# A change to a kernel

A Trainium2 kernel in raw Bass. Each change is traced through the code before it is run; then its result is given, and at the end why.

## The inputs

From the reference program:

~~~python
D_MODEL = 1024
BATCH = 1
SEQ = 1024
DEPTH = 1
DEC_BATCH = 8
DEC_SEQ = 1
PAST_LEN = 1024
PAGE_SIZE = 128
D_MIX = D_MODEL
RET_HEADS = 4
RET_DK = 128
RET_DV = 128
RET_QK_WIDTH = RET_HEADS * RET_DK
RET_WIDTH = RET_HEADS * RET_DV
RET_CHUNK = 128
ROPE_BASE = 10000.0
SWA_Q_HEADS = 8
SWA_KV_HEADS = 2
SWA_HD = 64
SWA_GROUP = SWA_Q_HEADS // SWA_KV_HEADS
SWA_WIDTH = SWA_Q_HEADS * SWA_HD
SWA_KV_WIDTH = SWA_KV_HEADS * SWA_HD
WINDOW = 128
SWA_BLOCK = WINDOW
IN_WIDTHS = (RET_QK_WIDTH, RET_QK_WIDTH, RET_WIDTH, RET_WIDTH, SWA_WIDTH, SWA_KV_WIDTH, SWA_KV_WIDTH)
D_IN = sum(IN_WIDTHS)
IN_SPLITS = tuple(int(v) for v in np.cumsum(IN_WIDTHS)[:-1])
PEER_HEADS = 8
PEER_N_KEYS = 128
PEER_N_EXPERTS = PEER_N_KEYS * PEER_N_KEYS
PEER_D_QUERY = 256
PEER_D_HALF = PEER_D_QUERY // 2
PEER_TOPK = 16
PEER_BLOCK = 128
RMS_EPS = 1e-6
kernel_name = "hymba_retention_swa_sink_peer_step"
_drawn_inputs = setup_inputs
def setup_inputs(seed: int = 0) -> dict:
    key = jax.random.key(seed)
    ks = jax.random.split(key, 15)
    f = jnp.float32
    nrm = lambda k, shp, sc: jax.random.normal(k, shp, f) * sc
    return {
        "x_prompt": nrm(ks[0], (BATCH, SEQ, D_MODEL), 1.0),
        "x_sample": nrm(ks[1], (DEC_BATCH, DEC_SEQ, D_MODEL), 1.0),
        "state_ret": nrm(ks[2], (DEC_BATCH, RET_HEADS, RET_DK, RET_DV), 1.0),
        "cache_swa_k": nrm(ks[3], (DEC_BATCH, WINDOW, SWA_KV_HEADS, SWA_HD), 1.0),
        "cache_swa_v": nrm(ks[4], (DEC_BATCH, WINDOW, SWA_KV_HEADS, SWA_HD), 1.0),
        "norm1_g": 1.0 + nrm(ks[5], (D_MODEL,), 0.02),
        "w_in": nrm(ks[6], (D_MODEL, D_IN), D_MODEL ** -0.5),
        "swa_sinks": nrm(ks[7], (SWA_Q_HEADS,), 0.5),
        "w_out": nrm(ks[8], (D_MIX, D_MODEL), D_MIX ** -0.5),
        "norm2_g": 1.0 + nrm(ks[9], (D_MODEL,), 0.02),
        "peer_w_q": nrm(ks[10], (D_MODEL, PEER_HEADS * PEER_D_QUERY), D_MODEL ** -0.5),
        "peer_sub_keys": nrm(ks[11], (PEER_HEADS, 2, PEER_N_KEYS, PEER_D_HALF), PEER_D_HALF ** -0.5),
        "peer_u": nrm(ks[12], (PEER_N_EXPERTS, D_MODEL), D_MODEL ** -0.5),
        "peer_v": nrm(ks[13], (PEER_N_EXPERTS, D_MODEL), PEER_HEADS ** -0.5),
        "final_g": 1.0 + nrm(ks[14], (D_MODEL,), 0.02),
    }
def setup_inputs(seed=0):
    import zlib
    import numpy as np
    out = dict(_drawn_inputs(seed))
    spreads = {}
    factors = {'swa_sinks': 30.469, 'final_g': 8.122}
    for name, (base, spread) in spreads.items():
        noise = np.random.default_rng([zlib.crc32(name.encode()), seed]).standard_normal(out[name].shape)
        drawn = base * np.exp(spread * noise) if base else spread * noise
        out[name] = __import__('jax').numpy.asarray(drawn.astype(out[name].dtype))
    for name, factor in factors.items():
        out[name] = (out[name] * factor).astype(out[name].dtype)
    return out
~~~

## The kernel

This version passes the check below. Parts that the changes do not touch are left out, as marked.

~~~python
from contextlib import ExitStack
import numpy as np
import concourse.bass as bass
from concourse import mybir
F32 = mybir.dt.float32
U32 = mybir.dt.uint32
ALU = mybir.AluOpType
ACT = mybir.ActivationFunctionType
AX = mybir.AxisListType.X
P = 128
D = 1024
KC = D // P
SEQ = 1024
NB = SEQ // P
NS = 8
NTOK = SEQ + NS
SPAD = 32
RH, HD = 4, 128
QH, KVH, SD = 8, 2, 64
GRP = QH // KVH
D_IN = 4 * RH * HD + QH * SD + 2 * KVH * SD
C_Q, C_K, C_V, C_G = 0, 512, 1024, 1536
# ... lines 23 to 26 left out
PH, TK, NK = 8, 16, 128
# ... lines 28 to 31 left out
RING = 8
ROWW = 2 * D
HP = P // 2
# ... lines 35 to 59 left out
S_SCALE = SD ** -0.5
# ... lines 61 to 65 left out
class Steps:
    def __init__(self, eng, sem):
        self.eng, self.sem, self.n = eng, sem, 0
    def did(self, ins):
        self.n += 1
        ins.then_inc(self.sem, 1)
    def sync(self):
        self.eng.wait_ge(self.sem, self.n)
# ... lines 74 to 84 left out
    gap, at = divmod(q - EARLY, HALFWAY - EARLY)
# ... lines 86 to 99 left out
    eng.nop(nofuse=True)
def build(nc, A, out):
    ctx = ExitStack()
    with ctx:
        def sb(name, shape, dt=F32):
            return ctx.enter_context(nc.sbuf_tensor(name, shape, dt))
        def sem(name):
            return ctx.enter_context(nc.semaphore(name))
        ring = sb("ring", [P, RING * ROWW])
        keyw = sb("keyw", [P, KC, NSC])
        wo = sb("wo", [P, KC, D])
        columns = sb("columns", [P, D_IN + 512])
        work = sb("work", [P, 2 * D])
# ... lines 113 to 116 left out
        gfb = sb("gfb", [P, D])
# ... lines 118 to 122 left out
        ident = sb("ident", [P, P])
# ... lines 124 to 134 left out
        qsT, proj = columns[:, 0:512], columns[:, 512:]
        ps = ctx.enter_context(nc.psum_tensor("ps", [P, 8, 512], F32))
        acc = ps[:, 0:2, :].rearrange("p a b -> p (a b)")
        quarter = [ps[g * SPAD:g * SPAD + NS, 0, 0:256] for g in range(4)]
        F = [ps[:, 2 + i, :] for i in range(6)]
        SA, SB = F[5], F[4]
# ... lines 141 to 144 left out
        row_u = [ring[:, r * ROWW:r * ROWW + D] for r in range(RING)]
# ... lines 146 to 149 left out
        at = [0]
# ... lines 151 to 155 left out
        hs1, hs2, fs1, fs2 = cols(1), cols(1), cols(1), cols(1)
        ssum, srec = cols(8), cols(8)
        dot, gel = cols(RING), cols(RING)
# ... lines 159 to 169 left out
        wof = wo[:].rearrange("p k n -> p (k n)")
# ... lines 171 to 174 left out
        part = space(ring[:, RING // 2 * ROWW:RING * ROWW])
        w_resting = [part(KC * LW) for _ in RESTING]
        wbuf.append(ring[:, RING // 2 * ROWW:RING // 2 * ROWW + KC * CW])
        x_spare = [part(D) for _ in range(2)]
        wo_first = by_k(ring[:, RING // 2 * ROWW:RING * ROWW])
        token_places = [h, xlo, xhi, *x_spare]
        place_of, use_of = [0, 1, 2, 3, 4, 1, 2, 3, 4], [1, 1, 1, 1, 1, 2, 2, 2, 2]
        swp = [h, proj]
        part = space(wof)
# ... lines 184 to 188 left out
        part = space(wof)
        xT_late = part(4 * D + KC * SPAD)
        stg_late = [part(LW) for _ in range(STG - 3)] + stg_wide
        w_late = [part(KC * LW) for _ in range(2)]
        part = space(wof)
        projs, ropes = part(D_IN), part(256)
        quarters = wof[:, KC * D - D_IN:]
        sT, ss, sr, pts, osT = part(96), part(64), part(P), part(64), part(32)
        prod = part(512)[0:NS, :]
        kw, vw, kwT = part(D).rearrange("p (s c) -> p s c", s=NS), part(D).rearrange("p (s c) -> p s c", s=NS), part(D)
        late_at = D_IN + 256 + 96 + 64 + P + 64 + 32 + 512
# ... lines 200 to 205 stand in the diff
            return tiles[:, n * D + k * P:n * D + (k + 1) * P]
        def of_sample(tiles, k):
            return tiles[:, 4 * D + k * SPAD:4 * D + (k + 1) * SPAD]
# ... lines 209 to 232 left out
        ld_wo, ld_wo_first = sem("ld_wo"), sem("ld_wo_first")
        ld_xT, ret_taken = sem("ld_xT"), sem("ret_taken")
        keyw_mm, keyw_out = sem("keyw_mm"), sem("keyw_out")
        root_in, root_out = sem("root_in"), sem("root_out")
# ... lines 237 to 251 left out
        mixT_mm, mixT_out, o_mm, x2_ready = sem("mixT_mm"), sem("mixT_out"), sem("o_mm"), sem("x2_ready")
        x2T_mm, x2T_out, sc_mm, sc_out = sem("x2T_mm"), sem("x2T_out"), sem("sc_mm"), sem("sc_out")
        best_shift, best_exp, topk_done = sem("best_shift"), sem("best_exp"), sem("topk_done")
        idx_taken, acc_out = sem("idx_taken"), sem("acc_out")
        gates_taken, x2_swapped, x2_taken = sem("gates_taken"), sem("x2_swapped"), sem("x2_taken")
        moved = [sem("moved0"), sem("moved1")]
        ld_row = [sem(f"ld_row{r}") for r in range(RING)]
        dots, gelus, diags, used = sem("dots"), sem("gelus"), sem("diags"), sem("used")
        residual_in, y_ready, st_y = sem("residual_in"), sem("y_ready"), sem("st_y")
        st_misc, st_state = sem("st_misc"), sem("st_state")
        sm = {n: sem("smp_" + n) for n in (
# ... lines 263 to 269 stand in the diff
        x_p = A["x_prompt"].rearrange("a t d -> (a t) d")
        x_s = A["x_sample"].rearrange("a t d -> (a t) d")
        y_p = out[0].rearrange("a t d -> (a t) d")
        y_s = out[1].rearrange("a t d -> (a t) d")
        N_CONST = 9 + NS
        block = ctx.enter_context(nc.Block())
        def rows_of(vector, n):
            return vector.rearrange("(a n) -> a n", a=1).to_broadcast([P, n])
        @block.sync
        def _(sp):
            def load_x(n):
                if n >= 5:
                    sp.wait_ge(counted, n - 3)
                elif n >= 3:
# ... lines 284 to 286 left out
            def load_w(c):
                if c >= 3:
                    sp.wait_ge(pj_mm, c - 2)
                if c == 0:
                    sp.dma_start(wbuf[0][:, 0:KC * LW], A["w_in"][0]).then_inc(ld_w_half, 16)
                    sp.dma_start(wbuf[0][:, KC * LW:], A["w_in"][1]).then_inc(ld_w[0], 16)
                    return
                sp.dma_start(wbuf[c % 3].rearrange("p (a f) -> p a f", a=2),
                             A["w_in"][2 * c:2 * c + 2].rearrange("a p f -> p a f")).then_inc(ld_w[c % 3], 16)
            def load_wqT(n):
# ... lines 297 to 300 left out
                sp.dma_start(wqT[n % 4], A["wqT"][n]).then_inc(ld_wq[n % 4], 16)
            def load_late(l):
# ... lines 303 to 309 left out
                sp.dma_start(buf, A["w_in"][l % LCH]).then_inc(landed, 16)
# ... lines 311 to 318 left out
            def late_loads():
# ... lines 320 to 323 left out
                for part_ in range(2):
# ... lines 325 to 327 left out
                    sp.dma_start(xT_late[:, 0:4 * D].rearrange("p (n f) -> p n f", n=4),
                                 A["xT"][4:8].rearrange("n p f -> p n f")).then_inc(ld_xT, 16)
                    sp.dma_start(xT_late[:, 4 * D:], A["xT_sample"]).then_inc(ld_xT, 16)
# ... lines 331 to 338 left out
            def sample():
# ... lines 340 to 343 left out
                sp.dma_start(ropes[0:NS, :], A["c_rope"][SEQ:NTOK, :]).then_inc(sm["columns"], 16)
                sp.dma_start(kw, A["cache_swa_k"]).then_inc(sm["kw"], 16)
                yield SAMPLE_AT + 9
                sp.wait_ge(sm["merged"], 3)
                sp.dma_start(proj_rows[SEQ:NTOK, C_KS:D_IN], projs[0:NS, C_KS:D_IN]).then_inc(sm["own_kv"], 16)
                sp.dma_start(vw, A["cache_swa_v"]).then_inc(sm["vw"], 16)
# ... lines 350 to 353 left out
                yield SAMPLE_AT + 14
# ... lines 355 to 361 left out
                yield SAMPLE_AT + 20
# ... lines 363 to 365 left out
                sp.dma_start(out[7], vw).then_inc(st_misc, 16)
                yield SAMPLE_AT + 47
                sp.wait_ge(sm["ov"], 1)
# ... lines 369 to 375 stand in the diff
                sp.wait_ge(topk_done, b * 2 + (half + 1))
                sp.dma_start(stage[HP:P, half, 0], moving[0:HP, half]).then_inc(moved[half], 16)
                sp.dma_start(stage[0:HP, half, 1], moving[HP:P, half]).then_inc(moved[half], 16)
            def load_early_columns(b):
# ... lines 380 to 382 left out
                sp.dma_start(columns[:, 512 - ROPE:512 + C_V], proj_d[b * P:(b + 1) * P, 0:EARLY_COLUMNS]
                             ).then_inc(ld_proj, 16)
            def load_columns(b):
                sp.dma_start(columns[:, 512 + C_V:], proj_d[b * P:(b + 1) * P, EARLY_COLUMNS:]).then_inc(ld_rest, 16)
# ... lines 387 to 389 left out
            def load_wo(b):
# ... lines 391 to 393 left out
                elif b == 2:
                    sp.wait_ge(pj_mm, NCH + HALFWAY)
                    late_stored(HALFWAY)
                elif b == 3:
# ... lines 398 to 403 stand in the diff
                sp.wait_ge(y_ready, b + 1)
                sp.dma_start(y_p[b * P:(b + 1) * P, :], xT).then_inc(st_y, 16)
            sp.dma_start(xT_first, A["xT"][0]).then_inc(ld_xT_first, 16)
            sp.dma_start(g1c, A["norm1_g"].rearrange("(k p) -> p k", p=P), allow_slow_non_contiguous=True).then_inc(ld_g1, 16)
# ... lines 408 to 411 left out
            for dst, src in [(ident[:], A["c_ident"]), (fold[:], A["c_fold"])]:
                sp.dma_start(dst, src).then_inc(ld_first, 16)
            loads = [(rope, A["c_rope"][0:P, :]), (qdec, A["c_qdec"]), (kdec, A["c_kdec"]),
                     (dmaskT[:].rearrange("p h m -> p (h m)"), A["c_dmaskT"]), (wmask[:], A["c_wmask"]),
                     (mask0, A["c_wmask0"]), (sinkb, rows_of(A["swa_sinks"], QH)), (iota16, A["c_iota"]),
                     (merge, A["c_merge"])]
            loads += [(sinks64[s * QH:(s + 1) * QH, :], A["swa_sinks"].rearrange("(q a) -> q a", a=1))
# ... lines 419 to 423 left out
            sp.dma_start(skT, A["sub_keysT"]).then_inc(ld_skT, 16)
            sp.dma_start(xT_early.rearrange("p (n f) -> p n f", n=3), A["xT"][1:4].rearrange("n p f -> p n f")
# ... lines 426 to 429 left out
            sp.dma_start(wo_first.rearrange("p k n -> p (k n)"), A["w_out"]).then_inc(ld_wo_first, 16)
# ... lines 431 to 437 left out
            sp.dma_start(proj_d[P:SEQ, 0:ROPE], A["c_rope"][P:SEQ, :]).then_inc(st_rope, 16)
# ... lines 439 to 480 left out
            sp.wait_ge(st_y, 16 * NB)
            sp.wait_ge(residual_in, NB)
            sp.dma_start(h[0:NS, :], x_s).then_inc(ld_res, 16)
            sp.wait_ge(mixs_ready, NB)
# ... lines 485 to 495 stand in the diff
            def fetch(r, experts):
                nc.gpsimd.indirect_dma_start(row[r], None, A["peer_uv"],
# ... lines 498 to 501 left out
            for b in range(NB):
                for half in range(2):
# ... lines 504 to 506 left out
                    for unit in range(half * SLOTS // 2, (half + 1) * SLOTS // 2):
                        if b == 0 and unit == RING // 2:
# ... lines 509 to 511 left out
                        fetch(unit % RING, idxg[:, half, unit % 2, unit // 2 % HPAIRS:unit // 2 % HPAIRS + 1])
            pool.wait_ge(sm["idx8"], 1)
            for hd in range(PH):
# ... lines 515 to 517 left out
        def _(pe):
            def T(o, i, n=P):
                return nc.tensor.transpose(o, i, ident[0:n, 0:n])
# ... lines 521 to 580 left out
            def sample():
# ... lines 582 to 610 left out
                for s in range(NS):
                    for j in range(KVH):
                        o = (SA[:, 128:160], SB[:, 0:32])[j]
# ... lines 614 to 617 left out
                yield SAMPLE_AT + 29
                pe.wait_ge(sm["s_out"], 1)
                T(SA[0:64, 160:288], ss).then_inc(sm["sr"], 1)
                yield SAMPLE_AT + 41
                pe.wait_ge(sm["p"], 1)
                T(SA[:, 288:352], sr[0:64, :], 64).then_inc(sm["pT"], 1)
                yield SAMPLE_AT + 46
# ... lines 625 to 628 left out
                for s in range(NS):
                    for j in range(KVH):
                        for half in range(2):
                            mm = nc.tensor.matmul(ov[half * SD:(half + 1) * SD, 2 * j:2 * j + 2, s],
# ... lines 633 to 673 stand in the diff
                t.then_inc(qkT_mm, 1)
                yield 15
                pe.wait_ge(qkT_out, b + 1)
                for hh in range(RH):
                    mm = nc.tensor.matmul(F[0][:, hh * P:(hh + 1) * P], xT[:, 512 + hh * P:512 + (hh + 1) * P],
# ... lines 679 to 683 left out
                for j in range(4):
                    T(F[2][:, j * P:(j + 1) * P], proj[:, C_QS + j * P:C_QS + (j + 1) * P])
                T(F[3][:, 0:P], proj[:, C_KS:C_VS]).then_inc(qsT_mm, 1)
                yield 19
                for hh in range(RH):
                    nc.tensor.matmul(F[1][:, hh * P:(hh + 1) * P], xT[:, hh * P:(hh + 1) * P], state[:, hh, :],
                                     start=True, stop=True)
# ... lines 691 to 698 stand in the diff
                mm.then_inc(kv_mm, 1)
                mixed[0] = b + 1
                yield 20
# ... lines 702 to 705 left out
                for hh in range(RH):
                    mm = nc.tensor.matmul(F[0][:, hh * P:(hh + 1) * P], x2[:, hh * P:(hh + 1) * P],
                                          proj[:, C_V + hh * P:C_V + (hh + 1) * P], start=True, stop=True)
# ... lines 709 to 712 left out
                for j in range(KVH):
# ... lines 714 to 717 left out
                    for q in range(8):
                        t = T(heads_of(j)[q // 4][:, q % 4 * P:(q % 4 + 1) * P], swp[j][:, q * P:(q + 1) * P])
# ... lines 720 to 741 left out
            def picking(b, rows, at):
                yield at
                if rows == P:
                    pe.wait_ge(mixT_out, b + 1)
# ... lines 746 to 778 left out
                if rows == P:
                    yield at + 44
                    pe.wait_ge(sc_out, b * 2 + 1)
# ... lines 782 to 800 left out
            def add_pair(b, p):
                pe.wait_ge(diags, b * PAIRS + (p + 1))
# ... lines 803 to 833 left out
            for b in range(NB):
# ... lines 835 to 837 left out
                for p in range(PAIRS):
# ... lines 839 to 842 left out
                    sample_due = advance(sample_, sample_due, b * TICKS + tick)
                    if b == NB - 1 and p == SPREAD_PAIR:
                        due = advance(steps, due, NB * TICKS)
# ... lines 846 to 853 stand in the diff
                for r in (2 * p, 2 * p + 1):
                    for g in range(4):
# ... lines 856 to 861 stand in the diff
            def copy(o, i, **kw_):
                return nc.scalar.activation(o, i, ACT.Copy, **kw_)
            roots = Steps(act, root_in)
            sample_roots = Steps(act, sm["root_in"])
            def root(o, of=roots, out_=root_out):
                of.n += 1
                of.sync()
                nc.scalar.activation(o, o, ACT.Sqrt).then_inc(out_, 1)
            def first_out(c):
                act.wait_ge(pj_mm, c + 1)
                copy(proj[:, c * CW:(c + 1) * CW], F[c % BANKS][:, 0:CW], scale=tok_root[:, 0:1]).then_inc(pj_out, 1)
            def late_out(q):
                act.wait_ge(pj_mm, NCH + q + 1)
                if q >= STG:
                    act.nop(nofuse=True)
                    act.wait_ge(st_pj[q % STG], 16 * (q // STG))
                if q == 0:
                    act.nop(nofuse=True)
# ... lines 880 to 882 left out
                copy(late_stage(q), F[4 + q % 2][:, 0:LW], **scale).then_inc(pj_out, 1)
# ... lines 884 to 895 left out
            def sample():
# ... lines 897 to 904 left out
                copy(sT, SA[:, 0:96]).then_inc(sm["qT_out"], 1)
                act.wait_ge(sm["kwT"], 1)
                copy(kwT[:, 0:512], SB).then_inc(sm["kwT_out"], 1)
                nc.scalar.activation(projs[0:NS, C_G:C_G + 512], projs[0:NS, C_G:C_G + 512], ACT.Silu
                                     ).then_inc(sm["silu_out"], 1)
                yield SAMPLE_AT + 22
                act.wait_ge(sm["kwT"], 2)
                copy(kwT[:, 512:1024], SB).then_inc(sm["kwT_out"], 1)
                yield SAMPLE_AT + 27
                act.wait_ge(sm["s"], 1)
                sv = ss.rearrange("p (s j i) -> p j s i", s=NS, j=KVH)
                for j in range(KVH):
                    src = (SA[:, 128:160], SB[:, 0:32])[j]
                    ins = copy(sv[:, j], src.rearrange("p (s i) -> p s i", s=NS), scale=S_SCALE)
                ins.then_inc(sm["s_out"], 1)
                yield SAMPLE_AT + 36
                act.wait_ge(sm["nmax"], 1)
                nc.scalar.activation(sr[0:64, :], sr[0:64, :], ACT.Exp, bias=n64[0:64, :],
                                     accum_out=r64[0:64, :])
                nc.scalar.activation(e64[0:64, :], sinks64[0:64, :], ACT.Exp, bias=n64[0:64, :]
                                     ).then_inc(sm["exp"], 1)
                yield SAMPLE_AT + 44
                act.wait_ge(sm["pT"], 1)
                copy(pts, SA[:, 288:352]).then_inc(sm["pT_out"], 1)
# ... lines 929 to 940 stand in the diff
                yield 15
                act.wait_ge(qkT_mm, b + 1)
# ... lines 943 to 947 left out
                me.did(copy(kTb[:, P:2 * P], F[3][:, 0:P]))
                copy(qsT[:], F[2]).then_inc(qsT_out, 1)
                yield 24
                act.wait_ge(ret_mm, b + 1)
                nc.scalar.activation(x2[:, 0:512], proj[:, C_G:C_G + 512], ACT.Silu).then_inc(silu_ready, 1)
                for j in range(KVH):
                    yield 26 + 6 * j
                    act.wait_ge(sw_nmax, b * 2 + (j + 1))
                    for q in range(GRP):
                        of = swp[j][:, q * 256:(q + 1) * 256]
                        me.did(nc.scalar.activation(of, of, ACT.Exp, bias=nmx[:, j * GRP + q:j * GRP + q + 1],
                                                    accum_out=rs[:, j * GRP + q:j * GRP + q + 1]))
                    own = es[:, j * GRP:(j + 1) * GRP]
                    nc.scalar.activation(own, own, ACT.Exp).then_inc(sw_exp, 1)
                    if j == 0:
                        yield 28
                        root(rstd)
                    yield 31 + 6 * j
                    act.wait_ge(pT_mm, b * 2 + (j + 1))
                    for n in range(2):
                        ins = copy(swp[j][:, n * 512:(n + 1) * 512], heads_of(j)[n])
                    ins.then_inc(pT_out, 1)
# ... lines 970 to 974 left out
                copy(xT, FF(0, 2)).then_inc(mixT_out, 1)
            def picking(b, rows, at):
# ... lines 977 to 988 left out
                for half in range(2):
                    yield at + 29 + half * 16 if b else at + 26 + half * 11
                    act.wait_ge(sc_mm, b * 4 + (2 * half + 2))
                    copy(proj[0:rows, half * D:(half + 1) * D], FF(2 * half, 2 + 2 * half)[0:rows, :]
                         ).then_inc(sc_out, 1)
# ... lines 994 to 1017 left out
            def weigh(b, p):
# ... lines 1019 to 1022 left out
                for side in range(2):
                    ins = copy(row_u[r + side][:, 0:HP], gdiag[:, p % 2 * 2 + side], scale=gel[:, r + side:r + side + 1])
                ins.then_inc(diags, 1)
# ... lines 1026 to 1029 left out
            def begin(b):
                take_gates(b, 0)
                gate_diagonals(0)
            def sum_out(b):
                act.wait_ge(x2_taken, b + 2)
                act.nop(nofuse=True)
                act.wait_ge(used, b * SLOTS + (SLOTS + RING))
# ... lines 1037 to 1051 left out
            for b in range(NB):
                begin(b)
                if b:
                    sum_out(b - 1)
                for p in range(PAIRS):
                    tick = 2 * p + 1
                    weigh(b, p)
                    if b and p == 1:
                        root(fs2)
# ... lines 1061 to 1066 left out
            act.nop(nofuse=True)
            act.wait_ge(used, NB * SLOTS + RING)
            copy(xT, acc).then_inc(acc_out, 1)
            root(fs2)
# ... lines 1071 to 1077 stand in the diff
            tt = nc.vector.tensor_tensor
            stt = nc.vector.scalar_tensor_tensor
            ts = nc.vector.tensor_scalar
            def tell(sem_, n=1):
                v.nop(nofuse=True).then_inc(sem_, n)
# ... lines 1083 to 1087 left out
            tell(zeroed, 1)
            tell(st_y, 16)
            tell(used, RING)
            tell(keyw_out, 2)
            sample_roots = Steps(v, sm["root_out"])
            def root_begin(o, i, scale, into=root_in):
                ts(o, i, scale, EPS, ALU.mult, ALU.add).then_inc(into, 1)
# ... lines 1095 to 1099 left out
            def root(o, i, scale):
                root_begin(o, i, scale)
                root_end(o)
# ... lines 1103 to 1139 left out
            def rotate(rows, pj, rp, temp):
# ... lines 1141 to 1152 left out
                for half, (a, b_, op) in enumerate(((0, 1, ALU.subtract), (2, 3, ALU.add))):
# ... lines 1154 to 1156 left out
            def gated_norm(rows, pj, o, sq, silu, sums, root_, silu_sem, count, done, at=0, between=(), into=root_in, of=roots):
                ov = o.rearrange("p (h e) -> p h e", h=RH)
                me.did(tt(sq, o, o, ALU.mult))
                me.sync()
                yield at
                me.did(nc.vector.tensor_reduce(sums[0:rows, :], sq.rearrange("p (h e) -> p h e", h=RH), AX, ALU.add))
                me.sync()
                root_begin(root_[0:rows, :], sums[0:rows, :], 1.0 / HD, into)
                yield at + 2
                yield from between
                yield at + 5
                root_end(root_[0:rows, :], of)
                me.did(tt(ov, ov, root_[0:rows, :].rearrange("p (h a) -> p h a", a=1).to_broadcast([rows, RH, HD]),
                          ALU.mult))
                yield at + 6
                v.wait_ge(silu_sem, count)
# ... lines 1173 to 1178 stand in the diff
                v.nop(nofuse=True)
                v.wait_ge(sm["merged"], 3)
                whole(rotate(NS, projs, ropes, rope_tmp))
                me.did(tt(prod, projs[0:NS, C_Q:C_Q + 512], projs[0:NS, C_K:C_K + 512], ALU.mult))
                me.sync()
                me.did(nc.vector.tensor_reduce(qk[0:NS, :], prod.rearrange("p (h e) -> p h e", h=RH), AX,
                                               ALU.add))
                me.sync()
                tell(sm["roped"])
                yield SAMPLE_AT + 33
# ... lines 1189 to 1195 left out
                ts(n64[0:64, :], m64[0:64, :], -1.0, None, ALU.mult).then_inc(sm["nmax"], 1)
                yield SAMPLE_AT + 39
                v.wait_ge(sm["exp"], 1)
                me.did(tt(m64[0:64, :], r64[0:64, :], e64[0:64, :], ALU.add))
                me.sync()
                me.did(nc.vector.reciprocal(m64[0:64, :], m64[0:64, :]))
# ... lines 1202 to 1212 stand in the diff
                              STEP_DECAY[hh], None, ALU.mult))
                me.sync()
                for hh in range(RH):
                    me.did(stt(o_s[:, hh * P:(hh + 1) * P], projs[0:NS, C_V + hh * P:C_V + (hh + 1) * P],
# ... lines 1217 to 1232 stand in the diff
                yield 8
                if first:
                    v.wait_ge(ld_const, 16 * N_CONST)
                    v.nop(nofuse=True)
                    v.wait_ge(pj_out, 3)
                else:
                    v.wait_ge(st_y, b * 16)
                    v.nop(nofuse=True)
                    v.wait_ge(ld_proj, b * 16)
                    v.nop(nofuse=True)
                yield from rotate(P, proj, rope, work)
                tell(roped)
                yield 12
                tt(x2[:, 512:1024].rearrange("p (h e) -> p h e", h=RH),
                   proj[:, C_K:C_K + 512].rearrange("p (h e) -> p h e", h=RH),
                   kdec.rearrange("p (h a) -> p h a", a=1).to_broadcast([P, RH, HD]), ALU.mult).then_inc(kd_ready, 1)
                yield 18
                v.wait_ge(st_mm, b + 1)
                tt(x2[:, 0:512], F[0], dmaskT[:].rearrange("p h m -> p (h m)"), ALU.mult).then_inc(stm_ready, 1)
# ... lines 1252 to 1254 left out
                me.did(tt(o.rearrange("p (h e) -> p h e", h=RH), F[1].rearrange("p (h e) -> p h e", h=RH),
                          qdec.rearrange("p (h a) -> p h a", a=1).to_broadcast([P, RH, HD]), ALU.mult))
# ... lines 1257 to 1286 left out
            def sliding(b, j, mask):
# ... lines 1288 to 1302 left out
                ts(nmx[:, of], mx[:, of], -1.0, None, ALU.mult).then_inc(sw_nmax, 1)
# ... lines 1304 to 1349 left out
            def choose(b, half, rows, at):
# ... lines 1351 to 1359 left out
                tt(g3, b3, b3[:, :, 0:1].to_broadcast([rows, HH, TK]), ALU.subtract).then_inc(best_shift, 1)
# ... lines 1361 to 1363 left out
            def number(b, half, rows, at):
# ... lines 1365 to 1392 left out
                if rows < P:
                    tt(g3, g3, srec[0:rows, 0:HH].rearrange("p (h a) -> p h a", a=1).to_broadcast([rows, HH, TK]),
                       ALU.mult).then_inc(topk_done, 1)
# ... lines 1396 to 1401 left out
                for side in range(2):
                    tok = slice(side * HP, (side + 1) * HP)
                    for which, to in ((side, stage[tok, half, side]), (1 - side, moving[tok, half])):
                        heads = slice(which * 2, which * 2 + 2)
                        nc.vector.tensor_copy(to[:, 0].bitcast(U32), num[tok, which * HPAIRS:(which + 1) * HPAIRS])
                        ins = tt(to[:, 1].rearrange("p (h k) -> p h k", h=2), g3[tok, heads],
                                 srec[tok, heads].rearrange("p (h a) -> p h a", a=1).to_broadcast([HP, 2, TK]), ALU.mult)
                ins.then_inc(topk_done, 1)
# ... lines 1410 to 1415 left out
            def picking(b, rows, at):
# ... lines 1417 to 1432 left out
                stt(xv, hv, hs2[0:rows, :], g2b[0:rows, :], ALU.mult, ALU.mult).then_inc(x2_ready, 1)
                for half in range(2):
                    begin = at + TOPK_AT + half * HALF_TICKS
# ... lines 1436 to 1458 left out
            def expert_dot(b, unit):
                r = unit % RING
                v.wait_ge(ld_row[r], b * (ROUNDS * 16) + (unit // RING * 16 + 16))
                ins = stt(row_u[r], row_u[r], 1.0, (xlo, xhi)[unit % 2][:], ALU.mult, ALU.mult,
                          accum_out=dot[:, r:r + 1])
                if unit % 2:
                    ins.then_inc(dots, 1)
# ... lines 1466 to 1470 left out
            def block_out_end():
                root_end(fs2)
                stt(xT, xT, fs2, gfb[:], ALU.mult, ALU.mult).then_inc(y_ready, 1)
# ... lines 1474 to 1490 left out
            for b in range(NB):
                take_over(b)
                for unit in range(SLOTS):
# ... lines 1494 to 1505 left out
                    if b == NB - 1 and unit == 2 * SPREAD_PAIR + 8:
                        v.wait_ge(sm["rowsx"], 1)
                        pick = qsT[:, P:2 * P]
                        both = proj[:, 0:2 * P]
                        for n in range(2):
                            me.did(tt(both[:, n * P:(n + 1) * P], F[2][:, n * P:(n + 1) * P], pick, ALU.mult))
                        me.sync()
                        me.did(nc.vector.tensor_reduce(proj[:, 256:256 + 2 * PH],
                                                       both.rearrange("p (n k) -> p n k", k=TK), AX, ALU.add))
                        me.sync()
                        nc.vector.tensor_copy(idx8[:], proj[:, 256:256 + PH]).then_inc(sm["idx8"], 1)
            xr = xlo[:]
            v.wait_ge(dots, NB * PAIRS)
            v.nop(nofuse=True)
            me.did(nc.vector.tensor_copy(xr, FF(0, 2)))
            me.sync()
# ... lines 1522 to 1548 stand in the diff
HALF_TICKS = 26
LATER_PACE = 1.3
LAST_AT = 10
SECOND_AT = PICK_AT + TOPK_AT + HALF_TICKS
SPREAD_PAIR = 48
_INS = ["x_prompt", "x_sample", "state_ret", "cache_swa_k", "cache_swa_v", "norm1_g", "swa_sinks", "w_out",
        "norm2_g", "final_g"]
_OUTS = [(1, SEQ, D), (NS, 1, D), (1, RH, HD, HD), (1, P, KVH, SD), (1, P, KVH, SD), (HD, NS, RH, HD),
         (P, NS, KVH * SD), (P, NS, KVH * SD)]
def constants():
# ... lines 1559 to 1570 left out
    pick = np.tile(t[:, None] % TK == np.arange(TK)[None, :], (1, PH))
    out = {
# ... lines 1573 to 1575 left out
        "c_dmaskT": dmask.reshape(P, RH * P),
        "c_qdec": np.exp((t[:, None] + 1.0) * LOG_DECAY[None, :]),
        "c_kdec": np.exp((P - 1.0 - t[:, None]) * LOG_DECAY[None, :]),
        "c_iota": np.tile(np.arange(TK), (P, 1)),
# ... lines 1580 to 1585 stand in the diff
    }
    return {k: np.ascontiguousarray(v.astype(f)) for k, v in out.items()}
def kernel(**inputs):
    import concourse.bacc as _bacc
    from concourse.bass_utils import run_bass_kernel_spmd as _run
# ... lines 1591 to 1598 left out
    arrays["xT_sample"] = np.zeros((P, KC, SPAD), np.float32)
    arrays["xT_sample"][:, :, 0:NS] = np.asarray(inputs["x_sample"]).reshape(NS, KC, P).transpose(2, 1, 0)
    arrays["xT_sample"] = arrays["xT_sample"].reshape(P, KC * SPAD)
# ... lines 1602 to 1620 left out
~~~

## The check

Each version is built for the chip and then run in the instruction-level simulator with its race detector on. The run must end, and the outputs must be finite and agree with the reference within bounds. A version can fail by a data race, a semaphore race, a deadlock, NaN or inf, wrong values, a read of memory that it has not written, or a refusal by the build. The simulator fills memory that was never written with NaN and refuses most reads of bytes that still belong to an earlier tile. The race detector takes semaphore waits and drains, with what follows from them, as order. Queue order serves between TensorE's matmuls and transposes, except in the row-tile case below; on another engine it does not order a compute instruction's write after an earlier compute instruction's read, whatever the distance. It also counts as data races, when nothing orders them, two engines on one PSUM bank and 32-partition quadrant, reads included; two matmuls from different row tiles of one tiling mode into one bank and quadrant; and two Pool instructions in which different Q7 cores both read or both write the same 16 partitions, the cores being counted from each operand's start partition. A wait on an engine's compute instruction covers its earlier compute instructions. Most reads of SBUF or PSUM bytes last written under another tensor's name are refused, padding included.

## Change 1, to the kernel above

~~~diff
--- before.py
+++ after.py
@@ -200,6 +200,7 @@
         st_s = wof[:, late_at:late_at + 4 * D].rearrange("p (s h e) -> p s h e", s=NS, h=RH)
         rope_tmp = wof[:, late_at + 2 * D:late_at + 4 * D]
         sel8, o_s = projs[:, C_Q:C_Q + D], projs[0:NS, C_QS:C_QS + 512]
+        same, gf_quarters = wof[:, 0:P], wof[:, P:P + 256]
         def token_rows(n):
             return NS if n == NB else P
         def of_tile(tiles, n, k):
@@ -263,7 +264,7 @@
             "kw", "vw", "sel", "qT", "qT_out", "kwT", "kwT_out", "s", "s_out", "sr", "nmax", "exp", "p", "pT",
             "pT_out", "qS", "qS_out", "qSn", "mixr", "mixT", "mixT_out", "vb", "vb_used", "st", "spread", "idx8",
             "rowsx", "roped", "columns", "silu_out", "ov", "st_in", "quarters", "merge_mm", "merged", "own_kv",
-            "root_in", "root_out")}
+            "root_in", "root_out", "last_sel", "last_sq", "last_sum")}
         proj_d = nc.dram_tensor("proj_scratch", [NTOK, ROPE + D_IN], F32).ap()
         proj_rows = proj_d[:, ROPE:]
         quarters_d = nc.dram_tensor("quarters_scratch", [P, D_IN], F32).ap()
@@ -369,7 +370,7 @@
                 sp.wait_ge(st_misc, 64)
                 sp.dma_start(st_s, A["state_ret"]).then_inc(sm["st_in"], 16)
                 sp.dma_start(sel8[0:NS, :], A["c_sel8"]).then_inc(sm["st_in"], 16)
-                yield SAMPLE_AT + 91
+                yield SAMPLE_AT + 83
                 sp.wait_ge(sm["st"], 1)
                 sp.dma_start(out[5], st_s).then_inc(st_state, 16)
             def move_picks(b, half):
@@ -398,6 +399,7 @@
                     sp.wait_ge(pj_mm, NCH + len(PIECES))
                     late_stored(len(PIECES))
                 else:
+                    sp.wait_ge(sm["mixT_out"], 2)
                     sp.wait_ge(st_state, 16)
                 sp.dma_start(wof, A["w_out"]).then_inc(ld_wo, 16)
             def store_y(b):
@@ -485,11 +487,18 @@
             sp.dma_start(out[2][0].rearrange("h d e -> d h e"), state[:]).then_inc(st_misc, 16)
             sp.dma_start(qsT[0:NS, 0:P], A["c_spread"]).then_inc(sm["sel"], 16)
             sp.dma_start(qsT[:, P:2 * P + NS], A["c_pick"]).then_inc(sm["sel"], 16)
+            sp.wait_ge(sc_out, NB * 2 + 2)
+            sp.dma_start(same, A["c_same"]).then_inc(sm["last_sel"], 16)
+            for g in range(4):
+                sp.dma_start(gf_quarters[g * SPAD:(g + 1) * SPAD, :],
+                             A["final_g"][g * 256:(g + 1) * 256].rearrange("(a n) -> a n", a=1).to_broadcast([SPAD, 256])
+                             ).then_inc(sm["last_sel"], 16)
             sp.wait_ge(y_ready, NB)
             sp.dma_start(y_p[(NB - 1) * P:NB * P, :], xT).then_inc(st_y, 16)
             sp.wait_ge(y_ready, NB + 1)
-            sp.dma_start(y_s, work[0:NS, 0:D]).then_inc(st_y, 16)
-            sp.wait_ge(st_y, 16 * (NB + 2))
+            for g in range(4):
+                sp.dma_start(y_s[:, g * 256:(g + 1) * 256], work[g * SPAD:g * SPAD + NS, 0:256]).then_inc(st_y, 16)
+            sp.wait_ge(st_y, 16 * (NB + 5))
             sp.wait_ge(st_misc, 80)
         @block.gpsimd
         def _(pool):
@@ -633,41 +642,41 @@
                                                   vw[:, s, j * SD:(j + 1) * SD], pv[:, s, j, :, half],
                                                   start=True, stop=True)
                 mm.then_inc(sm["ov"], 1)
-                yield SAMPLE_AT + 54
-                pe.wait_ge(sm["st_in"], 32)
                 for hh in range(RH):
+                    yield SAMPLE_AT + 54 + 2 * hh
+                    if hh == 0:
+                        pe.wait_ge(sm["st_in"], 32)
                     for s in range(NS):
                         mm = nc.tensor.matmul(SA[:, 96 + hh * NS + s:97 + hh * NS + s], st_s[:, s, hh, :],
                                               sT[:, hh * NS + s:hh * NS + s + 1], start=True, stop=True)
                 mm.then_inc(sm["qS"], 1)
-                yield SAMPLE_AT + 59
-                pe.wait_ge(sm["qS_out"], 1)
-                for hh in range(RH):
-                    t = T(SB[0:NS, hh * P:(hh + 1) * P], osT[:, hh * NS:(hh + 1) * NS])
-                t.then_inc(sm["qSn"], 1)
-                yield SAMPLE_AT + 71
+                yield SAMPLE_AT + 62
+                pe.wait_ge(sc_out, 8)
+                pe.wait_ge(x2_taken, 4)
+                for s in range(NS):
+                    if s:
+                        yield SAMPLE_AT + 62 + 2 * s
+                    if s == 2:
+                        pe.wait_ge(sm["qS_out"], 1)
+                        for hh in range(RH):
+                            t = T(SB[0:NS, hh * P:(hh + 1) * P], osT[:, hh * NS:(hh + 1) * NS])
+                        t.then_inc(sm["qSn"], 1)
+                    if s >= 4:
+                        pe.wait_ge(sm["vb_used"], s - 3)
+                    nc.tensor.matmul(F[s % 4], sel8[0:NS, s * P:(s + 1) * P], projs[0:NS, C_V:C_V + 512],
+                                     start=True, stop=True).then_inc(sm["vb"], 1)
+                yield SAMPLE_AT + 78
                 pe.wait_ge(sm["mixr"], 1)
                 for hh in range(RH):
                     t = T(SA[:, 384 + hh * NS:384 + (hh + 1) * NS],
                           projs[0:NS, C_MIX + hh * P:C_MIX + (hh + 1) * P], NS)
                 t.then_inc(sm["mixT"], 1)
-                yield SAMPLE_AT + 76
-                pe.wait_ge(sm["mixT_out"], 2)
-                pe.wait_ge(sc_out, 8)
-                pe.wait_ge(x2_taken, 4)
-                for s in range(NS):
-                    if s == 6:
-                        yield SAMPLE_AT + 82
-                    if s >= 6:
-                        pe.wait_ge(sm["vb_used"], s - 5)
-                    nc.tensor.matmul(F[(s + 4) % 6], sel8[0:NS, s * P:(s + 1) * P], projs[0:NS, C_V:C_V + 512],
-                                     start=True, stop=True).then_inc(sm["vb"], 1)
             def mixing(b):
                 yield 13
                 if b:
                     pe.wait_ge(x2_taken, b)
                 if b == 4:
-                    pe.wait_ge(sm["vb_used"], NS - 2)
+                    pe.wait_ge(sm["vb_used"], NS)
                 pe.wait_ge(roped, b + 1)
                 for j in range(8):
                     t = T(FF(0, 2)[:, j * P:(j + 1) * P], proj[:, j * P:(j + 1) * P])
@@ -691,8 +700,6 @@
                 pe.wait_ge(kd_ready, b + 1)
                 if 1 <= b < 4:
                     pe.wait_ge(pj_out, NCH + late_done[0])
-                elif b == 4:
-                    pe.wait_ge(sm["vb_used"], NS)
                 for hh in range(RH):
                     mm = nc.tensor.matmul(F[4][:, hh * P:(hh + 1) * P], x2[:, 512 + hh * P:512 + (hh + 1) * P],
                                           proj[:, C_V + hh * P:C_V + (hh + 1) * P], start=True, stop=True)
@@ -846,8 +853,8 @@
                         spread_samples()
             pe.wait_ge(acc_out, NB)
             for g in range(4):
-                mm = nc.tensor.matmul(quarter[g], ident[0:NS, 0:NS], h[0:NS, g * 256:(g + 1) * 256],
-                                      start=True, stop=False, skip_group_check=True)
+                mm = nc.tensor.matmul(ps[g * SPAD:(g + 1) * SPAD, 0, 0:256], ident[0:NS, 0:SPAD],
+                                      h[0:NS, g * 256:(g + 1) * 256], start=True, stop=False, skip_group_check=True)
             mm.then_inc(residual_in, 1)
             for p in range(RING // 2):
                 pe.wait_ge(diags, NB * PAIRS + p + 1)
@@ -856,6 +863,9 @@
                         mm = nc.tensor.matmul(quarter[g], row_u[r][:, 0:NS], row_v[r][:, g * 256:(g + 1) * 256],
                                               start=False, stop=(r == RING - 1), skip_group_check=True)
                     mm.then_inc(used, 1)
+            pe.wait_ge(sm["last_sel"], 16 * 5)
+            pe.wait_ge(sm["last_sq"], 1)
+            nc.tensor.matmul(F[0][:, 0:1], same, fs1, start=True, stop=True).then_inc(sm["last_sum"], 1)
         @block.scalar
         def _(act):
             me = Steps(act, act_steps)
@@ -929,12 +939,12 @@
                 yield SAMPLE_AT + 47
                 act.wait_ge(sm["ov"], 1)
                 copy(mixTs[:, 32:64], SA[:, 352:384]).then_inc(sm["mixT_out"], 1)
-                yield SAMPLE_AT + 57
+                yield SAMPLE_AT + 62
                 act.wait_ge(sm["qS"], 1)
                 copy(osT, SA[:, 96:128]).then_inc(sm["qS_out"], 1)
-                yield SAMPLE_AT + 65
+                yield SAMPLE_AT + 72
                 root(rstds[0:NS, :], sample_roots, sm["root_out"])
-                yield SAMPLE_AT + 73
+                yield SAMPLE_AT + 80
                 act.wait_ge(sm["mixT"], 1)
                 copy(mixTs[:, 0:32], SA[:, 384:416]).then_inc(sm["mixT_out"], 1)
             def mixing(b):
@@ -1071,7 +1081,7 @@
             for p in range(RING // 2):
                 act.wait_ge(dots, NB * PAIRS + (p + 1))
                 nc.scalar.activation(gel[:, 2 * p:2 * p + 2], dot[:, 2 * p:2 * p + 2], ACT.Gelu).then_inc(gelus, 1)
-            root(fs2[0:NS, :])
+            root(fs2)
         @block.vector
         def _(v):
             me, roots = Steps(v, dve_steps), Steps(v, root_out)
@@ -1173,6 +1183,16 @@
                 v.nop(nofuse=True)
                 me.sync()
                 tt(pj[0:rows, C_MIX:C_MIX + 512], o, silu, ALU.mult).then_inc(done, 1)
+            def updates(begin, end, at):
+                for s in range(begin, end):
+                    yield SAMPLE_AT + at + (s - begin)
+                    v.wait_ge(sm["vb"], s + 1)
+                    for hh in range(RH):
+                        me.did(stt(st_s[:, s, hh, :], F[s % 4][:, hh * P:(hh + 1) * P],
+                                   sT[:, 32 + hh * NS + s:33 + hh * NS + s], st_s[:, s, hh, :],
+                                   ALU.mult, ALU.add))
+                    me.sync()
+                    tell(sm["vb_used"])
             def sample():
                 yield SAMPLE_AT + 12
                 v.wait_ge(sm["columns"], 16)
@@ -1202,11 +1222,13 @@
                 me.sync()
                 ts(sp64, sp64, m64[0:64, :], None, ALU.mult).then_inc(sm["p"], 1)
                 for hh in range(RH):
-                    yield SAMPLE_AT + 59 + hh // 2
+                    yield SAMPLE_AT + 62 + hh // 2
                     if hh == 0:
                         v.wait_ge(sm["qS"], 1)
                     me.did(ts(st_s[:, :, hh, :], st_s[:, :, hh, :], STEP_DECAY[hh], None, ALU.mult))
-                yield SAMPLE_AT + 62
+                me.sync()
+                yield from updates(0, 2, 65)
+                yield SAMPLE_AT + 69
                 v.wait_ge(sm["qSn"], 1)
                 for hh in range(RH):
                     me.did(ts(prod[:, hh * P:(hh + 1) * P], SB[0:NS, hh * P:(hh + 1) * P],
@@ -1217,16 +1239,8 @@
                                qk[0:NS, hh:hh + 1], prod[:, hh * P:(hh + 1) * P], ALU.mult, ALU.add))
                 me.sync()
                 yield from gated_norm(NS, projs, o_s, prod, projs[0:NS, C_G:C_G + 512], ssqs, rstds, sm["silu_out"], 1,
-                                      sm["mixr"], SAMPLE_AT + 63, (), sm["root_in"], sample_roots)
-                for s in range(NS):
-                    yield SAMPLE_AT + 78 + s
-                    v.wait_ge(sm["vb"], s + 1)
-                    for hh in range(RH):
-                        me.did(stt(st_s[:, s, hh, :], F[(s + 4) % 6][:, hh * P:(hh + 1) * P],
-                                   sT[:, 32 + hh * NS + s:33 + hh * NS + s], st_s[:, s, hh, :],
-                                   ALU.mult, ALU.add))
-                    me.sync()
-                    tell(sm["vb_used"])
+                                      sm["mixr"], SAMPLE_AT + 70, updates(2, 4, 72), sm["root_in"], sample_roots)
+                yield from updates(4, NS, 77)
                 tell(sm["st"])
             def mixing(b, mask):
                 first = b == 0
@@ -1522,27 +1536,32 @@
             block_out_begin(NB - 1)
             block_out_end()
             v.wait_ge(sm["idx8"], 1)
+            own = qsT[:, 2 * P:2 * P + NS]
+            def sample_diagonals(p):
+                v.wait_ge(gelus, p + 1)
+                for r in (2 * p, 2 * p + 1):
+                    ins = ts(row_u[r][:, 0:NS], own, gel[:, r:r + 1], proj[:, 256 + PH + r:257 + PH + r],
+                             ALU.mult, ALU.mult)
+                ins.then_inc(diags, 1)
             for p in range(RING // 2):
                 for r in (2 * p, 2 * p + 1):
                     v.wait_ge(ld_row[r], NB * ROUNDS * 16 + 16)
                     ins = stt(row_u[r], row_u[r], 1.0, xr, ALU.mult, ALU.mult, accum_out=dot[:, r:r + 1])
                 ins.then_inc(dots, 1)
-            own = qsT[:, 2 * P:2 * P + NS]
-            for p in range(RING // 2):
-                v.wait_ge(gelus, p + 1)
-                for r in (2 * p, 2 * p + 1):
-                    ins = ts(row_u[r][:, 0:NS], own, gel[:, r:r + 1], proj[:, 256 + PH + r:257 + PH + r],
-                             ALU.mult, ALU.mult)
-                ins.then_inc(diags, 1)
+                if p:
+                    sample_diagonals(p - 1)
+            sample_diagonals(RING // 2 - 1)
             v.wait_ge(used, NB * SLOTS + 2 * RING)
-            ys = work[0:NS, 0:D]
-            for g in range(4):
-                me.did(nc.vector.tensor_copy(ys[:, g * 256:(g + 1) * 256], quarter[g]))
+            ys, sums = work[:, 0:256], F[0][:, 0:1]
+            v.wait_ge(sm["last_sel"], 16 * 5)
+            v.nop(nofuse=True)
+            me.did(nc.vector.tensor_copy(ys, ps[:, 0, 0:256]))
             me.sync()
-            me.did(stt(row_u[0][0:NS, :], ys, 1.0, ys, ALU.mult, ALU.mult, accum_out=fs1[0:NS, :]))
-            me.sync()
-            root(fs2[0:NS, :], fs1[0:NS, :], 1.0 / D)
-            stt(ys, ys, fs2[0:NS, :], gfb[0:NS, :], ALU.mult, ALU.mult).then_inc(y_ready, 1)
+            stt(row_u[0][:, 0:256], ys, 1.0, ys, ALU.mult, ALU.mult, accum_out=fs1).then_inc(sm["last_sq"], 1)
+            v.wait_ge(sm["last_sum"], 1)
+            v.nop(nofuse=True)
+            root(fs2, sums, 1.0 / D)
+            stt(ys, ys, fs2, gf_quarters, ALU.mult, ALU.mult).then_inc(y_ready, 1)
 SAMPLE_AT = 2 * TICKS + 57 + SKEW
 PICK_AT = 47
 TOPK_AT = 31
@@ -1580,6 +1599,7 @@
         "c_wmask": np.concatenate([prev, cur], 1),
         "c_wmask0": np.concatenate([np.full((P, P), MASKED), cur], 1),
         "c_merge": (t[:, None] % SPAD == s8[None, :]),
+        "c_same": (t[:, None] % SPAD == t[None, :] % SPAD),
         "c_sel8": np.repeat(np.eye(NS), P, axis=1),
         "c_spread": (s8[:, None] == p16[None, :]),
         "c_pick": np.concatenate([pick, p16[:, None] == s8[None, :]], 1),
~~~

### Trace

1. Hunks in order.
 - `same`, `gf_quarters`: views of `wof[:, 0:128]` and `[128:384]`.
 - Three new semaphores: `last_sel`, `last_sq`, `last_sum`.
 - SP stores `out[5]` at +83 instead of +91; the last `load_wo` also waits `mixT_out` 2.
 - SP tail: wait `sc_out` 18, five loads on `last_sel`, four stores of `y_s`, final `st_y` 16*13.
 - PE sample: qS spread over +54..+60; vb at +62..+76 in `F[s % 4]` (banks 2 to 5); qSn at s=2; mixT at +78 after vb.
 - PE `mixing(4)`: waits `vb_used` 8 at yield 13; the later `vb_used` wait goes.
 - PE tail: residual with M=32, then a matmul into `F[0][:, 0:1]`.
 - ACT: +62, +72, +80; `root(fs2)` on all rows.
 - DVE: `updates` split 0-2, 2-4, 4-8; tail on 128 partitions; diagonals interleaved with dots.
 - Constant `c_same`.

2. vb ring by hand. s=0..3 write banks 2, 3, 4, 5 at +62, +64, +66, +68. s=4 at +70 waits `vb_used` 1, told by DVE at +65. s=5 at +72 waits 2 (DVE +66), s=6 at +74 waits 3 (DVE +72), s=7 at +76 waits 4 (DVE +73). Each overwrite of bank s%4 waits for the update of s-4, since `s - 3` counts updates 0..s-4. DVE waits `vb` s+1 before reading. No bank is shared in time.

3. Do the sample's other waits form a cycle? s=2 waits `qS_out`, which ACT gives at +62 after qS at +60. qSn then goes into `SB`; DVE reads it at +69. `gated_norm` begins the root at +70, ACT takes it at +72, and `between` runs updates 2 and 3, whose matmuls were issued at +66 and +68. `root_end` is at +75, `mixr` at +76, mixT at +78, the ACT copy at +80. Updates 4..7 at +77..+80 use matmuls from +70..+76. Each producer is due ahead of its consumer.

4. Banks 2 to 5 at entry. The moved waits are `sc_out` 8 and `x2_taken` 4; they stand before s=0, so block 3's score copies and x2 swap have left those banks. The question is whether `x2_taken` 4 can come. `sum_out(b)` waits `x2_taken` b+2 in loop b+1, so the count of 4 appears to belong to `take_over(3)`, at absolute tick 384. The PE wait falls at 256+57+62+SKEW = 375+SKEW, and DVE's first `vb` wait at 378+SKEW. If DVE's wait came before its own `take_over(3)`, the two would block each other. That needs SKEW below 6. SKEW and `take_over` are in omitted lines, so this stays an unknown rather than a finding.

5. `mixing(4)` on PE: vb 7 is due at relative 133, five ticks into the next block, before yield 13, if both carry the same offset. Waiting `vb_used` 8 at 13 covers what the removed wait at yield 19 covered. Does it protect bank 6, where qSn sat? DVE's read of `SB` at +69 precedes updates 2..7 and their tells, so 8 covers it. Bank 7 holds mixT, read by ACT at +80. PE's later `qkT_out` wait takes an ACT instruction behind that copy, and the printed bank uses before it are `F[0]` and its neighbours. Closed on printed lines.

6. Operands in `wof` while order changes. vb reads `sel8` (columns 0..1023) and C_V (1024..1535); DVE now writes `o_s` (2048..2559) and C_MIX in parallel. The older order read `sel8` and C_V after C_MIX was written and gave right values, so C_MIX overlaps neither. `st_s` is scaled after `qS`, then `me.sync()`, then updated.

7. `load_wo` overwrites `projs`. vb no longer waits mixT, so `st_state` alone would not cover the mixT transposes; `sp.wait_ge(sm["mixT_out"], 2)` does, as ACT's second copy waits `mixT`. The `st_s` store waits `st`, after all eight updates.

8. `same` and `gf_quarters` overwrite w_out. `sc_out` gets two per picking, so 18 is the sample's second half. Its scores follow the output projection on PE, so the last reader of w_out is behind the wait. All five DMAs must land to reach 80, so the shared semaphore is waited at its full total. The name stays `wo`.

9. Residual: lhsT `ident[0:8, 0:32]`, K=8, M=32, out `[32g:32g+32, 0:256]`. Rows 8..31 get zeros, so `ps[:, 0, 0:256]` is written on all 128 partitions. Later matmuls write eight rows with start=False; the Trainium skill's PSUM page says bits are per quadrant and column and inactive rows keep their data. The first matmul clears only its own quadrant, so the four groups stand apart.

10. Tail arithmetic. `fs1[p]` is the quarter's square sum; `same` sums partitions equal mod 32, giving the full 1024 sum on each of the four. Padding rows give 0, then EPS: finite. Scale 1/D and the per-quadrant `final_g` quarter match. Stores take rows 32g..32g+7 into columns 256g.

11. Tail hazards. `F[0]` was last read by DVE's `xr` copy; PE waits `last_sq`, a later DVE instruction. `fs2`, `row_u[0]` and `work` are rewritten after `used`, which rests on `diags` from later DVE instructions, hence orders earlier DVE reads. The `sums` read waits `last_sum`. Vector takes one PSUM tensor there. ACT's `root(fs2)` still follows `root_in`.

12. Interleaved diagonals: trip p=1 runs dots 1, then waits `gelus` 1, which needs only dots of pair 0. The last call waits `gelus` 4 after dots 4. PE's `diags` order is unchanged. `st_y`: 16 told at start, 8*16 blocks, 4*16 quarters: 13*16 = 16*(NB+5).

13. Weighing. Values, banks and counts close. The riskiest access is vb 0 into `F[0]`, closed for races by `pe.wait_ge(x2_taken, 4)`; the same line is the one place a hang could arise, through an unprinted SKEW. With no printed line proving that cycle, the forecast is a pass, with deadlock second.

Verdict before the run: it passes the check (chance of passing: 73 in 100).

### Result

The version passed the check. It also gave the right result on a Trainium2 chip.

## Why change 1 passed

A near version failed with a data race:

~~~text
RaceCondition: Single-core race (core 0)
WRITE(wo) without proper synchronization with prior op READ(wo) which is PE instruction #2709, but this WRITE is only synchronized with PE instructions through #2704. The current op is SDMA packets on HWDGE queue of SP (qSPDynamicHW) engines 0,1,2,3,4,5,6,7,8,9,10,11,12,13,14,15 (#289 on engine 0).
Prior Instruction I-9307 :  PE Matmult wait:S[smp_mixr]>=1 out=[dt.float32@ps_set+3968:[[4096, 128], [1, 8]]] in=[dt.float32@ident_set:[[128, 8], [1, 8]], dt.float32@wo_set+1536:[[8192, 8], [1, 128]]] start_tensor_calc=True stop_tensor_calc=True is_transpose=True tile_size=(32, 128) tile_position=(0, 0) 
[cut]
~~~

From that version to this one:

~~~diff
--- before.py
+++ after.py
@@ -400,4 +400,5 @@
                     late_stored(len(PIECES))
                 else:
+                    sp.wait_ge(sm["mixT_out"], 2)
                     sp.wait_ge(st_state, 16)
                 sp.dma_start(wof, A["w_out"]).then_inc(ld_wo, 16)
@@ -487,5 +488,4 @@
             sp.dma_start(qsT[0:NS, 0:P], A["c_spread"]).then_inc(sm["sel"], 16)
             sp.dma_start(qsT[:, P:2 * P + NS], A["c_pick"]).then_inc(sm["sel"], 16)
-            sp.wait_ge(x2_taken, NB)
             sp.wait_ge(sc_out, NB * 2 + 2)
             sp.dma_start(same, A["c_same"]).then_inc(sm["last_sel"], 16)
~~~

The easiest place to break is the reload `sp.dma_start(wof, A["w_out"])`. `projs` lives in `wof`, and the four mixT transposes read `projs[0:NS, C_MIX + hh * P:...]` there.

In the kernel before the change, PE waited `pe.wait_ge(sm["mixT_out"], 2)` ahead of all the `vb` matmuls. The chain `vb`, updates, `st`, store, `st_state` therefore lay behind the transposes. Change 1 issues the `vb` matmuls first and mixT at `SAMPLE_AT + 78`, so `st_state` no longer implies that the transposes have read.

The added `sp.wait_ge(sm["mixT_out"], 2)` restores this. ACT's second increment follows `act.wait_ge(sm["mixT"], 1)`, which the last transpose raises, and a wait on an engine's compute instruction covers its earlier compute instructions.

The near version lacked that line. Its message names a DMA write to `wo` against I-9307, a transpose waiting `smp_mixr>=1` and reading `wo_set+1536`. Its output `ps_set+3968` is 7*512 + 384, that is `SA[:, 384...]`, the hh = 0 transpose. The write was ordered only through PE #2704, not #2709.

The rule comes from the check and the message: a DMA overwrite of bytes that another engine's compute instruction reads needs a wait chain, or an explicit drain with a wait behind it, that covers the last reader. The DMA skill page adds that DMA engines do not wait on semaphores, so the wait must stand on the issuing sequencer, here SP, ahead of the load. This version's right result on a chip was observed; no chip run of the near version is shown.

The trace in hindsight. Step 7 decided it: it said that `st_state` "alone would not cover the mixT transposes" and named the added `mixT_out` wait, which is what the near run shows. Step 4 rested on left-out SKEW and `take_over`; the pass settles that no such cycle exists. Step 6 inferred C_MIX's place from older behaviour; the message's `wo_set+1536` confirms it, just past C_V's 1024..1535. Step 5 leaned on left-out lines for bank 7, and the pass reports no conflict there.

To carry over. When work on one engine is reordered so that a reader moves behind the instructions whose completion released its buffer, check whether the overwriting DMA's waits still reach that reader, and not only the buffer's other users.
